# A change to a kernel

A Trainium2 kernel in raw Bass. Each change is traced through the code before it is run; then its result is given, and at the end why.

## The inputs

From the reference program:

~~~python
D_MODEL = 2048
BATCH = 1
SEQ = 256
DEPTH = 1
F32 = jnp.float32
MIX_WIDTH = D_MODEL
N_MIXERS = 4
GROUP_WIDTH = MIX_WIDTH // N_MIXERS
SWA_HEADS = 8
SWA_KV_HEADS = 2
SWA_HEAD_DIM = GROUP_WIDTH // SWA_HEADS
WINDOW = 128
SWA_BLOCK = 128
CONV_CH = GROUP_WIDTH
CONV_WIDTH = 31
MLA_HEADS = 4
MLA_Q_LORA = 512
MLA_KV_LORA = 256
MLA_NOPE = 128
MLA_ROPE = 64
MLA_V = GROUP_WIDTH // MLA_HEADS
MLA_QBLK = 128
ROPE_THETA = 10000.0
SSM_CH = GROUP_WIDTH
SSM_GROUP_IN = 16
SSM_GROUPS = SSM_CH // SSM_GROUP_IN
SSM_STATE = 64
DT_MIN = 0.001
DT_MAX = 0.1
REL_BUCKETS = 32
REL_MAX_DIST = 128
MEM_TOKENS = 256
XA_HEADS = 4
XA_HEAD_DIM = 128
N_EXPERT_GROUPS = 4
EXPERTS_PER_GROUP = 8
N_EXPERTS = N_EXPERT_GROUPS * EXPERTS_PER_GROUP
EXPERT_TOPK = 2
EXPERT_FF = 512
EXPERT_BLOCK = 256
NORM_EPS = 1e-6
NEG_INF = -1e30
IN_WIDTH = sum(IN_SPLITS)
kernel_name = 'hybrid_parallel_heads_hmoe_trunk'
~~~

The reference program's inputs, by name, type and shape:

~~~text
x: float32 [1, 256, 2048]
mem: float32 [1, 256, 2048]
rel_bias: float32 [32, 8]
ln_mix_g: float32 [1, 2048]
w_in: float32 [1, 2048, 3136]
swa_qn_g: float32 [1, 64]
swa_kn_g: float32 [1, 64]
swa_sinks: float32 [1, 8]
conv_dw_w: float32 [1, 31, 512]
conv_dw_b: float32 [1, 512]
conv_ln_g: float32 [1, 512]
conv_ln_b: float32 [1, 512]
conv_pw_w: float32 [1, 512, 512]
conv_pw_b: float32 [1, 512]
mla_qa_g: float32 [1, 512]
mla_kva_g: float32 [1, 256]
mla_wq_b: float32 [1, 512, 768]
mla_wkv_b: float32 [1, 256, 1024]
mla_qn_nope_g: float32 [1, 128]
mla_qn_rope_g: float32 [1, 64]
mla_kn_nope_g: float32 [1, 128]
mla_kn_rope_g: float32 [1, 64]
ssm_a_re: float32 [1, 32, 64]
ssm_a_im: float32 [1, 32, 64]
ssm_log_dt: float32 [1, 32]
ssm_b_re: float32 [1, 32, 64, 16]
ssm_b_im: float32 [1, 32, 64, 16]
ssm_c_re: float32 [1, 32, 16, 64]
ssm_c_im: float32 [1, 32, 16, 64]
ssm_d: float32 [1, 512]
ssm_glu_w: float32 [1, 512, 512]
ssm_glu_b: float32 [1, 512]
mix_out_g: float32 [1, 2048]
w_out: float32 [1, 2048, 2048]
ln_cross_g: float32 [1, 2048]
mem_ln_g: float32 [1, 2048]
xa_wq: float32 [1, 2048, 512]
xa_wk: float32 [1, 2048, 512]
xa_wv: float32 [1, 2048, 512]
xa_qn_g: float32 [1, 128]
xa_kn_g: float32 [1, 128]
xa_wo: float32 [1, 512, 2048]
ln_moe_g: float32 [1, 2048]
moe_w_group: float32 [1, 2048, 4]
moe_b_group: float32 [1, 4]
moe_w_expert: float32 [1, 2048, 32]
moe_b_expert: float32 [1, 32]
moe_w_gate: float32 [1, 32, 2048, 512]
moe_w_up: float32 [1, 32, 2048, 512]
moe_w_down: float32 [1, 32, 512, 2048]
~~~

## The kernel

This version passes the check below. Parts that the changes do not touch are left out, as marked.

~~~python
from contextlib import ExitStack
import numpy as np
import concourse.bass as bass
from concourse import mybir
F32 = mybir.dt.float32
F32R = mybir.dt.float32r
I32 = mybir.dt.int32
U32 = mybir.dt.uint32
ALU = mybir.AluOpType
ACT = mybir.ActivationFunctionType
AX = mybir.AxisListType
P = 128
T = 256
TT = T // P
D = 2048
# ... lines 16 to 29 left out
N_GROUPS, PER_GROUP = 4, 8
N_EXP = N_GROUPS * PER_GROUP
FF = 512
SLOTS = 32
COLS = 4
TABLE = 2 * T // SLOTS + 2
FIRST = 8
MAIN = FIRST + 1
PIECE = 2048
# ... lines 39 to 41 left out
WIDE = 2 * PIECE
PPE = 6
MOE_RING = 10
SLOT_ORDER = (3, 7, 9, 4, 8, 0, 1, 2, 5, 6)
# ... lines 46 to 48 left out
for _n, _w in (("ident", 128), ("eps", 1), ("ones", 128), ("ltri", 128), ("slot", 128), ("rev", 32), ("rev_group", 32),
# ... lines 50 to 57 left out
def constants():
# ... lines 59 to 62 left out
    put("ident", np.eye(P))
# ... lines 64 to 68 left out
    put("slot", np.arange(128)[None, :] % SLOTS + 1)
    put("rev", 64 - np.arange(N_EXP)[None, :])
    put("rev_group", 64 - (np.arange(N_EXP) // PER_GROUP)[None, :])
# ... lines 72 to 111 left out
TASK_NO = {name: i for i, name in enumerate(TASKS)}
# ... lines 113 to 128 left out
PIECE_NO = {key: i for i, key in enumerate(PIECES)}
NP = len(PIECES)
MAIN_ORDER = [SLOT_ORDER[(PPE * FIRST + k) % MOE_RING] for k in range(MOE_RING)]
LOOP_SLOTS = MAIN_ORDER[:PPE]
HEAD_PIECES = PPE * MAIN
HEAD_USES = [len([g for g in range(HEAD_PIECES) if SLOT_ORDER[g % MOE_RING] == i]) for i in range(MOE_RING)]
MAIN_PIECES = PPE * (N_EXP - MAIN)
FLOW = ("sel", "chosen_w", "x_rows", "x_rows_out", "x_cols", "x_cols_out", "pieces_done", "gu_out", "turned", "gate_th",
        "hid_part", "hid", "at_filled", "at_out", "y_out", "mixed", "added")
# ... lines 138 to 148 left out
TAPS = CONV_W * GC
SEMS = [
    "psum_filled", "psum_drained", "act_order", "dve_order", "pool_order",
    "row0_turned", "ident_in", "const_in", "front_const_in", "bias_in", "x_in0", "x_in1", "params_in", "state_in", "ssm_in", "gain_in", "rows_in", "mem_in", "mem1_in",
    "mem_gain_in", "cross_gain_in", "router_in", "dist_out", "band_in",
    "zeroed", "mean_sq", "root", "xn", "step_size", "lam_in", "lam_out", "ssm_lam", "ssm_b", "ssm_c", "scan_done",
    "conv_part", "conv_sum", "cq_n", "ckv_n", "mq_n", "mkv_n", "sq_n", "mem_sq", "mem_n", "gelu_in", "gelu_th", "gelu",
    "ml_max", "ml_exp", "ml_p", "sl_max", "sl_exp", "sl_p", "glu_o", "kx_n", "og_sq", "og_n", "conv_sq",
# ... lines 157 to 163 stand in the diff
    with ctx:
        def sb(name, shape, dt=F32, stack=ctx):
            return stack.enter_context(nc.sbuf_tensor(name, shape, dt))
        s = {n: ctx.enter_context(nc.semaphore(n)) for n in SEMS}
        head = {n: s[n] for n in FLOW}
        main = {n: ctx.enter_context(nc.semaphore(f"main_{n}")) for n in FLOW}
        main_in = [ctx.enter_context(nc.semaphore(f"main_in{i}")) for i in range(MOE_RING)]
        wide_in = [ctx.enter_context(nc.semaphore(f"wide_in{i}")) for i in range(MOE_RING)]
        slot_in = [ctx.enter_context(nc.semaphore(f"slot_in{i}")) for i in range(FRONT_RING)]
        bank = [ctx.enter_context(nc.psum_tensor(f"bank{i}", [P, 512], F32)) for i in range(8)]
# ... lines 174 to 178 left out
        ident = const("ident")
        X = sb("x_tok", [P, TT, D])
        ring = sb("ring", [P, RING * PIECE])
# ... lines 182 to 184 left out
        posm = sb("pos_masked", [P, TT, N_EXP])
        wgt = sb("token_weight", [P, TT, N_EXP])
# ... lines 187 to 213 left out
        scr = ring[:, FRONT_RING * PIECE:RING * PIECE]
# ... lines 215 to 268 left out
        late = sb("late_ring", [P, LATE * PIECE])
        YS = sb("y_slots", [P, 512])
        XGS = sb("x_slots", [P, 512])
        Y = sb("tokens_out", [P, TT, D])
        SEL = sb("select", [P, TT, SLOTS])
        GUS = sb("gate_up", [P, 256])
        XGT = sb("x_gathered", [P, 2, 4, COLS, SLOTS])
# ... lines 276 to 279 left out
        SWT = sb("weight_slots", [P, TT, P])
        TS = sb("token_columns", [P, 2 * TT])
        PD, RS = TS[:, 0:TT], TS[:, TT:2 * TT]
        RT = Y[:, 0, 0:1024]
        WR = Y[:, 0, 1024:1024 + KD * 36].rearrange("p (k n) -> p k n", k=KD)
        RB = Y[:, 1, :]
# ... lines 286 to 289 left out
        rows_bank, cols_bank, gu_bank, turn_bank = others[0:4]
        mix = others[4:7] + [bank[tab_at]]
        turned = turn_bank[:, 0:256].rearrange("p (t c) -> p t c", t=2)
# ... lines 293 to 312 left out
        in_w = inp["w_in"][0].rearrange("(p k) n -> p k n", k=KD)
        def piece_source(key):
# ... lines 315 to 318 left out
            if g in ("xv", "xk", "xq"):
                w = inp[{"xv": "xa_wv", "xk": "xa_wk", "xq": "xa_wq"}[g]][0]
                return w.rearrange("(p k) n -> p k n", k=KD)[:, 4 * q:4 * q + 4, :], 4, 512
            if g in ("glu", "pw"):
                w = inp[{"glu": "ssm_glu_w", "pw": "conv_pw_w"}[g]][0]
                return w.rearrange("(k p) n -> p k n", p=P), 4, 512
            if g == "wqb":
                w = inp["mla_wq_b"][0].rearrange("(p k) n -> p k n", k=4)
                return w[:, :, 384 * q:384 * q + 384], 4, 384
            if g == "wkvb":
                return inp["mla_wkv_b"][0].rearrange("(p k) n -> p k n", k=2), 2, 1024
            if g == "co":
                w = inp["xa_wo"][0].rearrange("(k p) n -> p k n", p=P)
                return w[:, :, 512 * q:512 * q + 512], 4, 512
            n = int(g[2:])
            w = inp["w_out"][0].rearrange("(k p) n -> p k n", p=P)
            return w[:, 4 * q:4 * q + 4, 512 * n:512 * n + 512], 4, 512
        def piece_view(key):
            _, k, n = piece_source(key)
            a = (PIECE_NO[key] % FRONT_RING) * PIECE
            return ring[:, a:a + k * n].rearrange("p (k n) -> p k n", k=k)
        def moe_source(e, q):
            if q < 4:
                w = inp["moe_w_up" if q % 2 else "moe_w_gate"][0].rearrange("e (p k) n -> p e k n", k=KD)
                return w[:, e, 8 * (q // 2):8 * (q // 2) + 8, :]
            w = inp["moe_w_down"][0].rearrange("e (h p k) n -> p e h k n", p=P, k=2)
            return w[:, e, q - 4, :, :]
        def moe_slot(i):
            if i < RING // 2:
                return ring[:, i * WIDE:i * WIDE + WIDE]
            a = (i - RING // 2) * WIDE
            return late[:, a:a + WIDE]
        def shape4(ap, q):
# ... lines 352 to 360 stand in the diff
            def sp_load(dst, src, sem):
                sp.dma_start(dst, src).then_inc(s[sem], 16)
            def expert(g):
                j, q, i = g // PPE, g % PPE, SLOT_ORDER[g % MOE_RING]
                sp.dma_start(shape4(moe_slot(i), q), moe_source(j, q)).then_inc(wide_in[i], 16)
            def first(*places):
                for place in places:
                    expert_half(SLOT_ORDER.index(place // 2), place % 2)
            def expert_half(g, h):
                j, q, i = g // PPE, g % PPE, SLOT_ORDER[g % MOE_RING]
                n = 4 if q < 4 else 1
                sp.dma_start(moe_slot(i)[:, PIECE * h:PIECE * h + PIECE].rearrange("p (k n) -> p k n", k=n),
                             moe_source(j, q)[:, n * h:n * h + n, :]).then_inc(wide_in[i], 16)
            sp.dma_start(X[:, 0, :], inp["x"][0, 0:P, :]).then_inc(s["x_in0"], 16)
            sp.dma_start(X[:, 1, :], inp["x"][0, P:T, :]).then_inc(s["x_in1"], 16)
            for i, key in enumerate(PIECES):
                if i >= FRONT_RING:
                    g, q = PIECES[i - FRONT_RING]
                    if g == "za" and q < 2:
                        sp.wait_ge(s["za_half"], 1)
                    elif g == "wo0" and q in WO_ORDER[0:2]:
                        sp.wait_ge(s["wo_half"], 1)
                    elif g in [f"wo{n}" for n in SEVEN]:
                        if q in (PAIRS[0][0], PAIRS[1][0]):
                            sp.wait_ge(s["wo_free"], SEVEN.index(int(g[2])) + 1)
# ... lines 386 to 391 left out
                if key == ("u", 3):
                    sp.dma_start(KF[:, :], const_d[:, N_KEPT:N_CONST]).then_inc(s["front_const_in"], 16)
                    for c, name in enumerate(("ssm_b_re", "ssm_b_im")):
                        sp_load(b_raw[:, c, :].rearrange("p (j i) -> p j i", i=16),
                             inp[name][0].rearrange("(j g) n i -> (g n) j i", g=2), "ssm_in")
                    for c, name in enumerate(("ssm_c_re", "ssm_c_im")):
                        sp_load(c_raw[:, c, 0:256].rearrange("p (j n) -> p j n", j=4),
                             inp[name][0].rearrange("(j g) o n -> (g o) j n", g=8), "ssm_in")
# ... lines 400 to 402 left out
                    sp.dma_start(XN[:, :], inp["mem"][0, 0:P, :]).then_inc(s["mem_in"], 16)
                    sp.dma_start(GB[:, :], inp["mem_ln_g"].to_broadcast([P, D])).then_inc(s["mem_gain_in"], 16)
                if key == ("cq", 0):
                    wait_filled(sp, "ssmC1")
                    sp.dma_start(XNO, inp["mem"][0, P:T, :]).then_inc(s["mem1_in"], 16)
# ... lines 408 to 413 left out
                if key == ("wo1", PAIRS[0][1]):
                    wait_filled(sp, "mo1")
                    sp.dma_start(GB2, inp["ln_cross_g"].to_broadcast([P, D])).then_inc(s["cross_gain_in"], 16)
                if key == ("co", 1):
                    wait_filled(sp, "wo3d")
                    for a, b, name in ((0, 4, "moe_w_group"), (4, 36, "moe_w_expert")):
                        sp.dma_start(WR[:, :, a:b], inp[name][0].rearrange("(k p) n -> p k n", p=P)).then_inc(
# ... lines 421 to 437 left out
            for h in range(2):
                if h == 0:
                    sp.wait_ge(s["quarter_done"], 1)
                else:
                    sp.wait_ge(head["pieces_done"], 2)
                for g in range(SPLIT):
                    expert_half(MOE_RING + g, h)
            for g in range(MOE_RING + SPLIT, HEAD_PIECES):
                sp.wait_ge(head["pieces_done"], g - MOE_RING + 1)
# ... lines 447 to 457 stand in the diff
                sp.wait_ge(head["pieces_done"], HEAD_PIECES - MOE_RING + g - PPE + 1)
                main_expert(g)
            sp.wait_ge(s["tables"], 1)
            n_reg = sp.value_load(n_blk[0:1, 0:1], min_val=2, max_val=TABLE)
            with sp.Fori(1, n_reg) as i:
                e = sp.value_load(blk_e[0:1, bass.ds(i, 1)], min_val=0, max_val=N_EXP - 1)
                for q in range(PPE):
                    sp.wait_ge(head["pieces_done"], tally(i, PPE, q + 1))
                    slot = LOOP_SLOTS[q]
                    sp.dma_start(moe_slot(slot).rearrange("p (e k n) -> p e k n", e=1, k=8 if q < 4 else 2),
                                 moe_source(bass.ds(e, 1), q)).then_inc(wide_in[slot], 16)
            for g in range(MOE_RING, MAIN_PIECES):
# ... lines 470 to 477 stand in the diff
            sp.wait_ge(s["stored"], 16 * TT * COLS)
        @block.gpsimd
        def _(pool):
            def load(dst, src, sem):
                pool.dma_start(dst, src).then_inc(s[sem], 16)
            load(VR[0:TAPS, 0:P], inp["conv_dw_w"][0].rearrange("w (k p) -> (w k) p", p=P), "params_in")
            for name, n in ROW_SIZE[:12]:
                load(VR[ROW[name]:ROW[name] + n, P:2 * P], inp[name][0].rearrange("(k p) -> k p", p=P), "params_in")
            for name in ("swa_qn_g", "swa_kn_g"):
                for i in range(2):
                    load(VR[ROW[name]:ROW[name] + 1, P + 64 * i:P + 64 * i + 64], inp[name], "params_in")
            load(VR[0:N_BUCKET, 256:264], inp["rel_bias"], "bias_in")
            load(VR[0:N_BUCKET + 1, 264:264 + BIAS_W], bucket_d, "bias_in")
            o = 0
            for name, n in (("swa_sinks", 8), ("mla_qn_rope_g", 64), ("mla_kn_rope_g", 64), ("moe_b_group", 4),
                            ("moe_b_expert", 32)):
                load(BC[:, o:o + n], inp[name].to_broadcast([P, n]), "rows_in")
                o += n
            load(GL[:, 0:4], inp["mla_qa_g"][0].rearrange("(p k) -> p k", k=4), "rows_in")
            load(GL[:, 4:6], inp["mla_kva_g"][0].rearrange("(p k) -> p k", k=2), "rows_in")
            load(GK[:, :], inp["ln_moe_g"][0].rearrange("(p k) -> p k", k=KD), "rows_in")
        @block.tensor
        def _(pe):
# ... lines 501 to 512 left out
            def transposes(name, ins, parts=P, cols=P):
                b = fill(name, cols=len(ins) * cols, parts=parts)
                for i, a in enumerate(ins):
                    mm = pe.transpose(b[:, cols * i:cols * i + cols], a, ident[0:a.shape[0], 0:a.shape[0]])
# ... lines 517 to 521 left out
            def token_major(name, pieces, lhs, tt, n, cols, at=0):
                b = fill(name, cols=cols)
                chunks = [(key, c) for key in pieces for c in range(piece_source(key)[1])]
                for i, (key, c) in enumerate(chunks):
# ... lines 526 to 531 left out
            def feature_major(name, pieces, rhs, first, n, between=None):
                if between is None:
# ... lines 534 to 538 left out
                for f in range(2):
                    if f and between is not None:
# ... lines 541 to 543 left out
                    for i, (key, c) in enumerate(chunks):
# ... lines 545 to 548 left out
                        if name == "za1" and f == 1 and i == 7:
                            mm.then_inc(s["za_half"], 1)
# ... lines 551 to 561 left out
            def c_products(half):
                b = fill(f"y{half}")
                for f in range(2):
                    pe.wait_ge(s["scan_done"], 4 * half + 2 * f + 2)
                    for q in range(4):
                        for c in range(2):
                            mm = pe.matmul(b[32 * q:32 * q + 32, T * f:T * f + T],
                                           CL[:, c, 2 * half + f, 32 * q:32 * q + 32], XS[:, c, 4 * f + q],
# ... lines 570 to 591 left out
            pe.transpose(b[:, 0:TAPS], VR[0:TAPS, 0:P], ident[0:TAPS, 0:TAPS])
            filled(pe.transpose(b[:, TAPS:TAPS + NROW], VR[0:NROW, P:2 * P], ident[0:NROW, 0:NROW]))
# ... lines 594 to 661 left out
            def window_scores(name, n, places):
# ... lines 663 to 666 left out
                for i, at in enumerate(places):
                    h = HEAD_AT[at]
                    r = slice(64 * (h % 2), 64 * (h % 2) + 64)
# ... lines 670 to 729 left out
            def latent_scores(name, n, heads):
                w = P * (n + 1)
                b = fill(name, cols=len(heads) * w)
                for i, h in enumerate(heads):
                    q = slice(P * n, P * n + P)
# ... lines 735 to 772 left out
            def mix_out(n, tt, places, b):
                for i in places:
# ... lines 775 to 780 left out
                    if tt == 1 and i == 1:
                        mm.then_inc(s["wo_half"], 1)
# ... lines 783 to 787 left out
            def mix_out_seven(n):
# ... lines 789 to 792 left out
                def weights(side, half):
                    def chunk(j):
# ... lines 795 to 797 left out
                        return piece_view(key)[:, j % 4, T * half:T * half + T]
                    return chunk
                def sums(w, need):
                    def chunk(j):
                        if j % 4 == 0:
                            pe.wait_ge(s["wo_s"], 8 * at + 4 * (j // 4) + need)
                        return w[:, j, :]
                    return chunk
                def thirds(j):
                    if j % 4 == 0:
                        pe.wait_ge(s["wo_s"], 8 * at + 4 * (j // 4) + 3)
# ... lines 809 to 814 left out
                pe.wait_ge(s["wo_t"], 8)
                filled(product(a[:, T:2 * T], turned_sum(1), sums(s2, 2)))
                if n < 3:
                    product(d[:, T:2 * T], turned_sum(2), thirds).then_inc(s["wo_free"], 1)
                pe.wait_ge(s["wo_s"], 8 * at + 8)
                filled(product(b[:, T:2 * T], turned_sum(3), weights(1, 1)))
                filled(product(c[:, 0:T], turned_sum(0), sums(s1, 1)))
                if n == 3:
                    product(d[:, T:2 * T], turned_sum(2), thirds).then_inc(s["wo_free"], 1)
# ... lines 824 to 839 left out
            def cross_query(half):
                b = bank[TASK_NO["xq1"] % 8]
                for q in (2 * half, 2 * half + 1):
# ... lines 843 to 933 left out
            def gather(f, b, tts=range(TT)):
                for tt in tts:
                    pe.wait_ge(f["sel"], tally(b, 2, tt + 1))
                    for c in range(COLS):
                        mm = pe.matmul(rows_bank[SLOTS * c:SLOTS * c + SLOTS, :], SEL[:, tt, :],
# ... lines 939 to 942 left out
            def keep_busy(n):
                for _ in range(n):
                    pe.matmul(gu_bank[:, 0:256], ident, X[:, 0, 0:256], start=True, stop=True)
# ... lines 946 to 954 left out
            def turn_rows(f, b):
                pe.wait_ge(f["x_rows_out"], tally(b, 1, 1))
                for k in range(4):
                    mm = pe.transpose(cols_bank[:, P * k:P * k + P], XGS[:, P * k:P * k + P], ident)
                mm.then_inc(f["x_cols"], 1)
            def gate_up(f, b, i, at, arrived_at, slots):
                if i == 0:
                    pe.wait_ge(f["x_cols_out"], tally(b, 1, 1))
                    pe.wait_ge(f["gu_out"], tally(b, 1, 0))
                if i % 2 == 0:
                    for slot in slots:
                        pe.wait_ge(*arrived_at(slot))
                pieces = [moe_slot(slot) for slot in slots]
                for k in range(4 * i, 4 * i + 4):
                    for c in range(COLS):
                        a = FF * (k % 8) + 256 * (c % 2)
                        mm = pe.matmul(gu_bank[SLOTS * c:SLOTS * c + SLOTS, 0:256], XGT[:, at, k % 4, k // 4, :],
                                       pieces[c // 2][:, a:a + 256], start=k == 0, stop=k == KD - 1)
                if f is head and isinstance(b, int) and b + i == 0:
                    mm.then_inc(s["quarter_done"], 1)
                if i % 2:
                    mm.then_inc(f["pieces_done"], 2)
            def turn_weights(f, b):
                pe.wait_ge(f["chosen_w"], tally(b, 2, 2))
                pe.wait_ge(f["hid"], tally(b, 1, 0))
                for tt in range(TT):
                    mm = pe.transpose(turn_bank[:, 256 + P * tt:256 + P * tt + P], SW[:, tt, :], ident)
                mm.then_inc(f["at_filled"], 1)
            def turn_hidden(f, b):
                pe.wait_ge(f["at_out"], tally(b, 1, 1))
                pe.wait_ge(f["gu_out"], tally(b, 1, 1))
                for t in range(2):
                    mm = pe.transpose(turn_bank[:, P * t:P * t + P], GUS[:, :].rearrange("p (f t) -> p t f", t=2)[:, t, :], ident)
                mm.then_inc(f["turned"], 1)
            def hidden_chunk(k):
                return HID[:, k % 2, SLOTS * (k // 2):SLOTS * (k // 2) + SLOTS]
            def down(f, b, arrived_at, slots):
                pe.wait_ge(f["hid"], tally(b, 1, 1))
                for k in range(4):
                    if k % 2 == 0:
                        pe.wait_ge(*arrived_at(slots[k // 2]))
                    w = moe_slot(slots[k // 2])[:, PIECE * (k % 2):PIECE * (k % 2) + PIECE]
                    for c in range(COLS):
                        mm = pe.matmul(rows_bank[SLOTS * c:SLOTS * c + SLOTS, :], hidden_chunk(k),
                                       w[:, 512 * c:512 * c + 512], start=k == 0, stop=k == 3)
                    if k % 2:
                        mm.then_inc(f["pieces_done"], 1)
            def combine(f, b, tt):
                if tt == 0:
                    pe.wait_ge(f["y_out"], tally(b, 1, 1))
                    pe.wait_ge(f["at_out"], tally(b, 1, 1))
                pe.wait_ge(f["added"], tally(b, 2, tt))
                for c in range(COLS):
# ... lines 1008 to 1039 stand in the diff
            turn_rows(head, 0)
            keep_busy(1)
            def arrived_first(g):
                slot = SLOT_ORDER[g % MOE_RING]
                return wide_in[slot], 16 * (g // MOE_RING + 2) + (16 if g >= MOE_RING and g % MOE_RING < SPLIT else 0)
            def straight(f, j, last, place, arrived_at):
                if f is head and j == 0:
                    for i in range(3):
# ... lines 1048 to 1051 left out
                        gate_up(f, j, i, 0, arrived_at, place[2 * (i // 2):2 * (i // 2) + 2])
                    gather(f, 1)
                    turn_weights(f, j)
                    gate_up(f, j, 3, 0, arrived_at, place[2:4])
                    turn_rows(f, 1)
                    turn_hidden(f, j)
                    return
                gate_up(f, j, 0, j % 2, arrived_at, place[0:2])
                if f is head and j == 1:
                    wait_task(pe, "tab")
# ... lines 1062 to 1067 stand in the diff
                if j < last:
                    turn_rows(f, j + 1)
                if j:
                    combine(f, j - 1, 1)
                turn_weights(f, j)
                gate_up(f, j, 3, j % 2, arrived_at, place[2:4])
                turn_hidden(f, j)
            for j in range(FIRST):
                place = [SLOT_ORDER[(PPE * j + q) % MOE_RING] for q in range(PPE)]
                def arrived_head(slot, j=j, place=place):
                    return arrived_first(PPE * j + place.index(slot))
                straight(head, j, FIRST - 1, place, arrived_head)
                down(head, j, arrived_head, place[4:6])
            for tt in range(TT):
                combine(head, FIRST - 1, tt)
            n_reg = pe.value_load(n_blk[0:1, 0:1], min_val=2, max_val=TABLE)
            with pe.Fori(1, n_reg) as i:
                def arrived_late(slot):
                    return wide_in[slot], i * 16 + 16 * HEAD_USES[slot] + (16 if slot in SLOT_ORDER[:SPLIT] else 0)
                gather(head, i)
                turn_rows(head, i)
                for n in range(4):
                    if n == 3:
                        turn_weights(head, i)
                    gate_up(head, i, n, 1, arrived_late, LOOP_SLOTS[2 * (n // 2):2 * (n // 2) + 2])
                turn_hidden(head, i)
                down(head, i, arrived_late, LOOP_SLOTS[4:6])
                for tt in range(TT):
                    combine(head, i, tt)
            pe.wait_ge(head["added"], tally(n_reg, 2, 0))
            gather(main, 0)
            turn_rows(main, 0)
            last = N_EXP - MAIN - 1
            for j in range(last + 1):
                place = [MAIN_ORDER[(PPE * j + q) % MOE_RING] for q in range(PPE)]
                def arrived_main(slot, j=j, place=place):
                    if j == 0:
                        return wide_in[slot], n_reg * 16 + 16 * HEAD_USES[slot] + (16 if slot in SLOT_ORDER[:SPLIT] else 0)
                    g = PPE * j + place.index(slot)
                    uses = len([a for a in range(PPE, g + 1) if a % MOE_RING == g % MOE_RING])
                    return main_in[slot], 16 * uses + (16 if g >= MAIN_PIECES - 2 else 0)
# ... lines 1109 to 1119 stand in the diff
            task = [0]
            act.dma_start(K[:, 0:N_FIRST], const_d[:, 0:N_FIRST]).then_inc(s["ident_in"], 16)
            act.dma_start(GM[:, :], inp["ln_mix_g"][0].rearrange("(p k) -> p k", k=KD)).then_inc(s["gain_in"], 16)
            for r, name in enumerate(("ssm_a_re", "ssm_a_im")):
                act.dma_start(SR[:, r, :], inp[name][0].rearrange("(j g) n -> j (g n)", g=2)).then_inc(s["state_in"], 16)
            act.dma_start(SM[0:SSM_TILES, 0:2], inp["ssm_log_dt"][0].rearrange("(j g) -> j g", g=2)).then_inc(
                s["state_in"], 16)
            def drain(name, dst, view=None, cols=512, parts=P, func=ACT.Copy, scale=1.0, bias=None):
# ... lines 1128 to 1130 left out
                src = src if view is None else view(src)
                task[0] += 1
                if bias is None:
# ... lines 1134 to 1137 left out
            def drain_parts(name, parts):
# ... lines 1139 to 1142 left out
                for i, (dst, src, kw) in enumerate(parts):
# ... lines 1144 to 1177 left out
            for q in range(4):
                act.wait_ge(s["psum_filled"], q + 1)
                for k in range(4):
                    nc.scalar.activation(HT[:, 4 * q + k, 0:P], bank[q][:, P * k:P * k + P], ACT.Copy,
# ... lines 1182 to 1243 left out
            for tt in range(TT):
                drain_parts(f"cqT{tt}", [(CQT[:, k, P * tt:P * tt + P], lambda b, k=k: b[:, P * k:P * k + P],
                                          dict(func=ACT.Copy, scale=GL[:, k:k + 1])) for k in range(4)])
            drain_parts("ckvT", [(CKVT[:, k, :], lambda b, k=k: b[:, T * k:T * k + T],
                                  dict(func=ACT.Copy, scale=GL[:, 4 + k:5 + k])) for k in range(2)])
# ... lines 1249 to 1317 left out
            act.wait_ge(s["row0_mixed"], 1)
# ... lines 1319 to 1343 left out
            def quarter_square(n, c):
                wait_task(act, f"co{c}{n}")
                st.link(nc.scalar.activation(XGS[:, :], X[:, n, 512 * c:512 * c + 512], ACT.Square,
# ... lines 1347 to 1395 left out
            def drain_rows(f, b):
                act.wait_ge(f["x_rows"], tally(b, 1, 1))
                act.wait_ge(f["x_cols"], tally(b, 1, 0))
                nc.scalar.activation(XGS[:, :], rows_bank[:, :], ACT.Copy).then_inc(f["x_rows_out"], 1)
            def block_middle(f, b):
                act.wait_ge(f["at_filled"], tally(b, 1, 1))
                act.wait_ge(f["mixed"], tally(b, 2, 0))
                nc.scalar.activation(flat(SWT[:, :, :]), turn_bank[:, 256:512], ACT.Copy).then_inc(f["at_out"], 1)
                act.wait_ge(f["pieces_done"], tally(b, PPE, 4))
                nc.scalar.activation(GUS[:, :], gu_bank[:, 0:256], ACT.Copy).then_inc(f["gu_out"], 1)
                act.wait_ge(f["turned"], tally(b, 1, 1))
                nc.scalar.activation(TH[:, :, :], gate_t, ACT.Tanh, scale=0.5).then_inc(f["gate_th"], 1)
            def block_end(f, b):
                act.wait_ge(f["pieces_done"], tally(b, PPE, PPE))
                nc.scalar.activation(YS[:, :], rows_bank[:, :], ACT.Copy).then_inc(f["y_out"], 1)
# ... lines 1411 to 1422 left out
                block_middle(head, i)
                block_end(head, i)
            act.wait_ge(head["mixed"], tally(n_reg, 2, 0))
            drain_rows(main, 0)
            last = N_EXP - MAIN - 1
            for j in range(last + 1):
                if j < last:
                    drain_rows(main, j + 1)
# ... lines 1431 to 1443 stand in the diff
            link = st.link
            v = nc.vector
            def bc(ap, shape):
                return ap.to_broadcast(shape)
            def rsqrt(r):
                a, y, w = (SM[:, o:o + r] for o in (160, 176, 192))
                link(v.tensor_scalar(w.bitcast(I32), a.bitcast(I32), 1, None, ALU.arith_shift_right))
                link(v.tensor_scalar(y.bitcast(I32), w.bitcast(I32), -1.0, float(0x5F3759DF), ALU.mult, ALU.add))
# ... lines 1452 to 1456 left out
            def root_column(at, rest=None):
                a, y, w = SM[:, 160:161], SM[:, 176:177], SM[:, 192:193]
                if rest is None:
# ... lines 1460 to 1563 left out
            for c, part in enumerate((cos1, sin1)):
# ... lines 1565 to 1570 left out
            for half in range(2):
                r = mag[:, HALF * half:HALF * half + HALF].unsqueeze(2)
                for c in range(2):
                    link(v.tensor_copy(DECAY[:, half, c], bc(r, [P, HALF, CHUNK])))
                link(v.memset(DECAY[:, half, :, :, 0], 0.0))
# ... lines 1576 to 1580 left out
            def turn_states(half, g, out, back, sem=None):
                sh = [P, 4, CHUNKS, CHUNK]
                tiles = slice(HALF * half + 4 * g, HALF * half + 4 * g + 4)
# ... lines 1584 to 1592 left out
            def scan_half(half):
                tiles = slice(HALF * half, HALF * half + HALF)
                for g in range(2):
                    wait_task(dve, f"bu{HALF * half + 4 * g + 3}")
                    turn_states(half, g, ALU.add, ALU.subtract)
                decay = DECAY[:, half].rearrange("p c j k -> p (c j k)")
# ... lines 1599 to 1606 left out
                for g in range(2):
                    turn_states(half, g, ALU.subtract, ALU.add, "scan_done")
# ... lines 1609 to 1700 left out
            def group_square(g, squares, total=None):
                o = OT[:, 4 * g:4 * g + 4, :]
                link(v.tensor_tensor(squares, o, o, ALU.mult), None if total is not None else "og_sq")
                if total is not None:
# ... lines 1705 to 1740 left out
            def row_maximum(scores, n, w, base, sem, sink=None):
                m, neg = SM[:, 208:208 + n], SM[:, 224 + base:224 + base + n]
                link(v.tensor_reduce(m, scores.rearrange("p (h w) -> p h w", w=w), AX.X, ALU.max))
                if sink is not None:
# ... lines 1745 to 1802 left out
            def row_sums(pair):
                hi, lo = (OT[:, 4 * q:4 * q + 4, :] for q in PAIRS[pair])
                t1, t2, t3, t4 = (WT[:, i, 4 * pair:4 * pair + 4, :] for i in range(4))
                link(v.tensor_tensor(t1, hi[:, :, P:T], lo[:, :, P:T], ALU.add), "wo_t")
                link(v.tensor_tensor(t2, t1, hi[:, :, 0:P], ALU.subtract), "wo_t")
                link(v.tensor_tensor(t3, hi[:, :, 0:P], hi[:, :, P:T], ALU.subtract), "wo_t")
                link(v.tensor_tensor(t4, lo[:, :, 0:P], t2, ALU.subtract), "wo_t")
            def weight_sums(n, pair, which):
                hi, lo = (piece_view((f"wo{n}", q)) for q in PAIRS[pair])
                s1, s2, s4 = (w[:, 4 * pair:4 * pair + 4, :] for w in WS[n])
                if which == 0:
# ... lines 1814 to 1816 left out
                    link(v.tensor_tensor(s1, hi[:, :, T:2 * T], hi[:, :, 0:T], ALU.subtract), "wo_s")
                    link(v.tensor_tensor(s2, lo[:, :, T:2 * T], s1, ALU.subtract), "wo_s")
                else:
                    link(v.tensor_tensor(hi[:, :, T:2 * T], lo[:, :, T:2 * T], hi[:, :, T:2 * T], ALU.subtract), "wo_s")
                    link(v.tensor_tensor(s4, lo[:, :, 0:T], s2, ALU.subtract), "wo_s")
# ... lines 1822 to 1831 left out
            def add_first(n):
# ... lines 1833 to 1835 left out
                v.tensor_tensor(x0, x0, b[:, :], ALU.add).then_inc(s["wo_add"], 1)
                v.tensor_tensor(halves(x1), halves(x1), twice(b[:, 0:T]), ALU.add).then_inc(s["wo_add"], 1)
                dve.wait_ge(s["wo_add"], at + 1)
                v.tensor_tensor(x01, x01, b[:, 0:T], ALU.add).then_inc(s["wo_add"], 1)
                dve.wait_ge(s["wo_add"], at + 2)
                v.tensor_tensor(halves(x1), halves(x1), twice(b[:, T:2 * T]), ALU.add).then_inc(s["psum_drained"], 1)
            def add_row(n):
# ... lines 1843 to 1845 left out
                dve.wait_ge(s["wo_add"], at + 3)
# ... lines 1847 to 1849 left out
                v.tensor_tensor(x, x, c[:, 0:T], ALU.add).then_inc(s["row0_mixed" if n == 3 else "wo_add"], 1)
                x = tokens(n, 1, T, 2 * T)
                v.tensor_tensor(x, x, c[:, 0:T], ALU.add).then_inc(s["psum_drained"], 1)
            def add_last(n):
                b = part_filled(f"wo{n}d")
                at = 5 * SEVEN.index(n) + 4
                if n < 3:
                    dve.wait_ge(s["wo_add"], at)
                    at += 1
                x1, x = tokens(n, 1, 0, 2 * T), tokens(n, 1, 0, T)
                v.tensor_tensor(x1, x1, b[:, :], ALU.add).then_inc(s["wo_add"], 1)
                dve.wait_ge(s["wo_add"], at)
# ... lines 1862 to 1909 left out
            place = [16]
            def take(n):
                place[0] += n
                return RB[:, place[0] - n:place[0]]
# ... lines 1914 to 1920 left out
            def choose(tt):
                groups, experts = RL[:, tt, 0:4], RL[:, tt, 4:36]
                g_top, g_at = first_best(groups, N_GROUPS)
                in_g, rest = take(N_EXP), take(N_EXP)
                link(v.tensor_scalar(in_g, const("rev_group"), g_at, NEG, ALU.not_equal, ALU.mult))
                link(v.tensor_tensor(in_g, in_g, experts, ALU.add))
                tops, marks = [], [take(N_EXP) for _ in range(2)]
                for k, x in enumerate((in_g, rest)):
                    top, at = first_best(x, N_EXP)
# ... lines 1930 to 1945 left out
            def token_weights(tt, marks):
                dve.wait_ge(s["g_exp"], 2 * tt + 2)
                part = RB[:, 8 * tt:8 * tt + 8]
                p1, w2, t = take(1), take(1), take(N_EXP)
# ... lines 1950 to 1955 left out
            slot = const("slot")
            def select(f, b, e, tt):
                if b:
                    dve.wait_ge(f["x_rows"], b)
                v.tensor_scalar(SEL[:, tt, :], slot[:, 0:SLOTS], posm[:, tt, e:e + 1], RS[:, tt:tt + 1],
                                ALU.is_equal, ALU.mult).then_inc(f["sel"], 1)
            def weigh(f, b, e):
                if b:
                    dve.wait_ge(f["at_filled"], b)
                for tt in range(TT):
                    v.tensor_scalar(SW[:, tt, :], slot, posm[:, tt, e:e + 1], wgt[:, tt, e:e + 1], ALU.is_equal,
# ... lines 1967 to 2005 left out
            gain = bc(GK[:, :].rearrange("p (c k) -> p k c", c=COLS).unsqueeze(3), [P, 4, COLS, SLOTS])
            def drain_cols(f, b, at):
                dve.wait_ge(f["x_cols"], tally(b, 1, 1))
                v.tensor_tensor(XGT[:, at, :, :, :], cols_bank[:, :].rearrange("p (k c s) -> p k c s", k=4, c=COLS), gain,
# ... lines 2010 to 2013 left out
            nb, cum = take(N_EXP), take(N_EXP)
            link(v.tensor_scalar(nb, cnt, float(SLOTS), None, ALU.is_gt))
            for m in range(2, T // SLOTS):
                link(v.scalar_tensor_tensor(nb, cnt, float(m * SLOTS), nb, ALU.is_gt, ALU.add))
            link(v.tensor_tensor_scan(cum, const("ones")[:, 0:N_EXP], nb, 0.0, ALU.mult, ALU.add))
            link(v.tensor_scalar(n_blk[:, :], cum[0:1, N_EXP - 1:N_EXP], 2.0, None, ALU.add))
            be, before, after, started = take(1), take(1), take(1), take(N_EXP)
            link(v.tensor_scalar(started, cum, const("extra"), None, ALU.is_le))
            link(v.tensor_reduce(be, started, AX.X, ALU.add))
            link(v.tensor_scalar(after, be, float(N_EXP), float(MAIN - N_EXP), ALU.is_ge, ALU.mult))
# ... lines 2024 to 2029 left out
            assert place[0] <= D
            link(v.tensor_scalar(RT[:, 360:360 + TABLE], ident[:, 0:TABLE], be, None, ALU.mult))
            link(v.tensor_scalar(RT[:, 360 + TABLE:360 + 2 * TABLE], ident[:, 0:TABLE], before, None, ALU.mult),
                 "columns")
            wait_task(dve, "tab")
            link(v.tensor_scalar(blk_e[:, :], RT[0:1, 480:480 + TABLE], float(N_EXP - 1), None, ALU.min))
            link(v.tensor_scalar(off[:, :], RT[:, 480 + TABLE:480 + 2 * TABLE], float(SLOTS), None, ALU.mult), "tables")
# ... lines 2037 to 2041 left out
            def add(f, b, tt, first=False):
                dve.wait_ge(f["mixed"], tally(b, 2, tt + 1))
                for c in range(COLS):
                    y = Y[:, tt, 512 * c:512 * c + 512]
                    x = X[:, tt, 512 * c:512 * c + 512] if first else y
                    ins = v.tensor_tensor(y, x, mix[c][:, :], ALU.add)
                ins.then_inc(f["added"], 1)
# ... lines 2049 to 2064 left out
            with dve.Fori(1, n_reg) as i:
                e = dve.value_load(blk_e[0:1, bass.ds(i - 1, 1)], min_val=0, max_val=N_EXP - 1)
# ... lines 2067 to 2069 left out
                for tt in range(TT):
                    v.tensor_scalar(PD[:, tt:tt + 1], posm[:, tt, bass.ds(e, 1)], at, None,
                                    ALU.subtract).then_inc(s["over_part"], 1)
                dve.wait_ge(s["over_part"], i * 2)
                for tt in range(TT):
                    v.tensor_scalar(SEL[:, tt, :], slot[:, 0:SLOTS], PD[:, tt:tt + 1], RS[:, tt:tt + 1], ALU.is_equal,
                                    ALU.mult).then_inc(head["sel"], 1)
                for tt in range(TT):
                    v.tensor_scalar(SW[:, tt, :], slot, PD[:, tt:tt + 1], wgt[:, tt, bass.ds(e, 1)], ALU.is_equal,
# ... lines 2079 to 2085 left out
            for tt in range(TT):
                select(main, 0, MAIN, tt)
            weigh(main, 0, MAIN)
            drain_cols(main, 0, 0)
            last = N_EXP - MAIN - 1
            for j in range(last + 1):
                if j < last:
                    for tt in range(TT):
                        select(main, j + 1, MAIN + j + 1, tt)
                if j:
                    add(main, j - 1, 0)
                if j < last:
                    drain_cols(main, j + 1, (j + 1) % 2)
                if j:
                    add(main, j - 1, 1)
# ... lines 2101 to 2110 stand in the diff
        'ssm_b_re', 'ssm_b_im', 'ssm_c_re', 'ssm_c_im', 'ssm_d', 'ssm_glu_w', 'ssm_glu_b', 'mix_out_g', 'w_out',
        'ln_cross_g', 'mem_ln_g', 'xa_wq', 'xa_wk', 'xa_wv', 'xa_qn_g', 'xa_kn_g', 'xa_wo', 'ln_moe_g',
        'moe_w_group', 'moe_b_group', 'moe_w_expert', 'moe_b_expert', 'moe_w_gate', 'moe_w_up', 'moe_w_down']
def kernel(**inputs):
    import concourse.bacc as _bacc
    from concourse.bass_utils import run_bass_kernel_spmd as _run
    nc = _bacc.Bacc("TRN2", target_bir_lowering=False, num_devices=1)
    arrays, args = {}, {}
# ... lines 2119 to 2130 left out
~~~

## The check

Each version is built for the chip and then run in the instruction-level simulator with its race detector on. The run must end, and the outputs must be finite and agree with the reference within bounds. A version can fail by a data race, a semaphore race, a deadlock, NaN or inf, wrong values, a read of memory that it has not written, or a refusal by the build. The simulator fills memory that was never written with NaN and refuses most reads of bytes that still belong to an earlier tile.

## Change 1, to the kernel above

~~~diff
--- before.py
+++ after.py
@@ -157,7 +157,7 @@
     "conv_y", "conv_th", "conv_z", "c_sq", "c_n", "qx_n", "xl_max", "xl_exp", "xl_p", "m_sq", "m_scale", "router_w", "g_parts",
     "g_exp", "choice", "columns", "tables", "sink_in", "sel", "chosen_w", "x_rows", "x_rows_out", "x_cols", "x_cols_out",
     "pieces_done", "gu_out", "turned", "gate_th", "hid_part", "hid", "at_filled", "at_out", "y_out", "mixed", "added",
-    "za_half", "wo_half", "wo_t", "wo_s", "wo_free", "wo_add", "row0_mixed", "over_part", "quarter_done", "last_down", "last_out", "last_mixed", "last_added", "last_copied", "stored",
+    "za_half", "tail_in", "wo_half", "wo_t", "wo_s", "wo_free", "wo_add", "row0_mixed", "over_part", "quarter_done", "last_down", "last_out", "last_mixed", "last_added", "last_copied", "stored",
 ]
 def trunk(nc, inp, const_d, bucket_d, out):
     ctx = ExitStack()
@@ -352,9 +352,9 @@
             return ap.rearrange("p (k n) -> p k n", k=8 if q < 4 else 2)
         def tally(b, per, more):
             return per * b + more if isinstance(b, int) else b * per + (per * (FIRST - 1) + more)
-        last_rows = [rows_bank, turn_bank]
-        last_y = [YS, XGS]
-        last_kept = [cols_bank, gu_bank]
+        last_rows = [rows_bank, turn_bank, rows_bank]
+        last_y = [YS, XGS, YS]
+        last_kept = {2: [cols_bank, gu_bank], 3: [mix[0], mix[1]]}
         block = ctx.enter_context(nc.Block())
         @block.sync
         def _(sp):
@@ -447,11 +447,19 @@
                 expert(g)
             def main_expert(g):
                 j, q, i = MAIN + g // PPE, g % PPE, MAIN_ORDER[g % MOE_RING]
-                if j == N_EXP - 1 and q >= 4:
+                if j == N_EXP - 1 and q == 4:
                     w = inp["moe_w_down"][0].rearrange("e (h p k) n -> p e h k n", p=P, k=2)
                     for h in range(2):
                         sp.dma_start(moe_slot(i)[:, PIECE * h:PIECE * h + PIECE].rearrange("p (k n) -> p k n", k=2),
-                                     w[:, j, h, :, 1024 * (q - 4):1024 * (q - 4) + 1024]).then_inc(main_in[i], 16)
+                                     w[:, j, h, :, 0:1024]).then_inc(main_in[i], 16)
+                elif j == N_EXP - 1 and q == 5:
+                    w = inp["moe_w_down"][0].rearrange("e (h p k) n -> p e h k n", p=P, k=2)
+                    for c in range(2):
+                        for h in range(2):
+                            a = PIECE * c + PIECE // 2 * h
+                            sp.dma_start(moe_slot(i)[:, a:a + PIECE // 2].rearrange("p (k n) -> p k n", k=2),
+                                         w[:, j, h, :, 1024 + 512 * c:1536 + 512 * c]).then_inc(
+                                             s["tail_in"] if c else main_in[i], 16)
                 else:
                     sp.dma_start(shape4(moe_slot(i), q), moe_source(j, q)).then_inc(main_in[i], 16)
             for g in range(PPE, MOE_RING):
@@ -470,8 +478,8 @@
                 sp.wait_ge(main["pieces_done"], g - MOE_RING + 1)
                 main_expert(g)
             for name, n, tt, c in (("last_added", 1, 0, 0), ("last_added", 2, 0, 1), ("last_added", 3, 1, 0),
-                                   ("last_added", 4, 1, 1), ("last_added", 5, 0, 2), ("last_copied", 1, 1, 2),
-                                   ("last_added", 6, 0, 3), ("last_copied", 2, 1, 3)):
+                                   ("last_added", 4, 1, 1), ("last_copied", 1, 0, 2), ("last_copied", 2, 1, 2),
+                                   ("last_copied", 3, 1, 3), ("last_added", 5, 0, 3)):
                 sp.wait_ge(s[name], n)
                 sp.dma_start(out[0, P * tt:P * tt + P, 512 * c:512 * c + 512],
                              Y[:, tt, 512 * c:512 * c + 512]).then_inc(s["stored"], 16)
@@ -1008,32 +1016,49 @@
                     r = slice(SLOTS * c, SLOTS * c + SLOTS)
                     mm = pe.matmul(mix[c][:, :], SWT[r, tt, :], YS[r, :], start=True, stop=True)
                 mm.then_inc(f["mixed"], 1)
-            def last_down(h, arrived_at, slot):
-                if h == 0:
+            def last_down(n, arrived_at, slot):
+                if n == 0:
                     pe.wait_ge(main["hid"], N_EXP - MAIN)
-                pe.wait_ge(*arrived_at(slot))
-                w = moe_slot(slot).rearrange("p (k n) -> p k n", k=4)
-                for k in range(2):
-                    for c in range(2):
-                        for half in range(2):
-                            r = SLOTS * (2 * c + half)
-                            mm = pe.matmul(last_rows[h][r:r + SLOTS, :], hidden_chunk(2 * half + k),
-                                           w[:, 2 * half + k, 512 * c:512 * c + 512], start=k == 0, stop=k == 1)
+                if n == 2:
+                    pe.wait_ge(s["tail_in"], 32)
+                else:
+                    pe.wait_ge(*arrived_at(slot))
+                if n == 0:
+                    w = moe_slot(slot).rearrange("p (k n) -> p k n", k=4)
+                    for k in range(2):
+                        for c in range(2):
+                            for half in range(2):
+                                r = SLOTS * (2 * c + half)
+                                mm = pe.matmul(last_rows[0][r:r + SLOTS, :], hidden_chunk(2 * half + k),
+                                               w[:, 2 * half + k, 512 * c:512 * c + 512], start=k == 0, stop=k == 1)
+                else:
+                    if n == 2:
+                        pe.wait_ge(s["last_out"], 1)
+                    w = moe_slot(slot)[:, PIECE * (n - 1):PIECE * n].rearrange("p (k n) -> p k n", k=4)
+                    for k in range(4):
+                        mm = pe.matmul(last_rows[n][SLOTS * k:SLOTS * k + SLOTS, :], hidden_chunk(k), w[:, k, :],
+                                       start=True, stop=True)
                 mm.then_inc(s["last_down"], 1)
-            def keep_token_columns():
-                pe.wait_ge(main["added"], 2 * (N_EXP - MAIN - 1))
-                for c in range(2):
-                    pe.matmul(last_kept[c][:, :], ident, Y[:, 1, 512 * (2 + c):512 * (2 + c) + 512], start=True, stop=False)
-            def last_combine(h):
-                pe.wait_ge(s["last_out"], h + 1)
+            def keep_token_columns(c):
+                if c == 2:
+                    pe.wait_ge(main["added"], 2 * (N_EXP - MAIN - 1))
+                else:
+                    pe.wait_ge(s["last_added"], 2)
                 for tt in range(TT):
-                    if h == 1 and tt == 0:
-                        pe.wait_ge(s["last_added"], 2)
-                    for c in range(2):
-                        r = slice(2 * SLOTS * c, 2 * SLOTS * c + 2 * SLOTS)
-                        kept = h == 1 and tt == 1
-                        b = last_kept[c] if kept else mix[TT * tt + c]
-                        pe.matmul(b[:, :], SWT[r, tt, :], last_y[h][r, :], start=not kept,
+                    if c == 2 or tt == 1:
+                        pe.matmul(last_kept[c][tt][:, :], ident, Y[:, tt, 512 * c:512 * c + 512], start=True, stop=False)
+            def last_combine(n):
+                pe.wait_ge(s["last_out"], n + 1)
+                for tt in range(TT):
+                    if n == 0:
+                        for c in range(2):
+                            r = slice(2 * SLOTS * c, 2 * SLOTS * c + 2 * SLOTS)
+                            pe.matmul(mix[2 * c + tt][:, :], SWT[r, tt, :], last_y[0][r, :], start=True,
+                                      stop=True).then_inc(s["last_mixed"], 1)
+                    else:
+                        kept = n == 1 or tt == 1
+                        b = last_kept[n + 1][tt]
+                        pe.matmul(b[:, :], SWT[:, tt, :], last_y[n][:, :], start=not kept,
                                   stop=True).then_inc(s["last_mixed"], 1)
             gather(head, 0, (1,))
             keep_busy(1)
@@ -1062,6 +1087,13 @@
                 if j:
                     combine(f, j - 1, 0)
                 gate_up(f, j, 1, j % 2, arrived_at, place[0:2])
+                if f is main and j == last:
+                    combine(f, j - 1, 1)
+                    turn_weights(f, j)
+                    gate_up(f, j, 2, j % 2, arrived_at, place[2:4])
+                    gate_up(f, j, 3, j % 2, arrived_at, place[2:4])
+                    turn_hidden(f, j)
+                    return
                 if j < last:
                     gather(f, j + 1)
                 gate_up(f, j, 2, j % 2, arrived_at, place[2:4])
@@ -1109,11 +1141,14 @@
                 straight(main, j, last, place, arrived_main)
                 if j < last:
                     down(main, j, arrived_main, place[4:6])
-            keep_token_columns()
-            for h in range(2):
-                last_down(h, arrived_main, place[4 + h])
-            for h in range(2):
-                last_combine(h)
+            keep_token_columns(2)
+            last_down(0, arrived_main, place[4])
+            last_down(1, arrived_main, place[5])
+            last_combine(0)
+            last_combine(1)
+            keep_token_columns(3)
+            last_down(2, arrived_main, place[5])
+            last_combine(2)
         @block.scalar
         def _(act):
             st = Steps(act, "act_order")
@@ -1431,13 +1466,21 @@
                 block_middle(main, j)
                 if j < last:
                     block_end(main, j)
-            for h in range(2):
-                act.wait_ge(s["last_down"], h + 1)
-                nc.scalar.activation(last_y[h][:, :], last_rows[h][:, :], ACT.Copy).then_inc(s["last_out"], 1)
-            for c in range(2):
-                act.wait_ge(s["last_mixed"], 3 * TT + c + 1)
-                nc.scalar.activation(Y[:, 1, 512 * (2 + c):512 * (2 + c) + 512], last_kept[c][:, :],
+            def last_rows_out(n):
+                act.wait_ge(s["last_down"], n + 1)
+                if n == 2:
+                    act.wait_ge(s["last_mixed"], 4)
+                nc.scalar.activation(last_y[n][:, :], last_rows[n][:, :], ACT.Copy).then_inc(s["last_out"], 1)
+            def last_copy(c, tt, mixed):
+                act.wait_ge(s["last_mixed"], mixed)
+                nc.scalar.activation(Y[:, tt, 512 * c:512 * c + 512], last_kept[c][tt][:, :],
                                      ACT.Copy).then_inc(s["last_copied"], 1)
+            last_rows_out(0)
+            last_rows_out(1)
+            last_copy(2, 0, 5)
+            last_copy(2, 1, 6)
+            last_rows_out(2)
+            last_copy(3, 1, 8)
         @block.vector
         def _(dve):
             st = Steps(dve, "dve_order")
@@ -2101,10 +2144,11 @@
                 hidden(main, j)
                 if j < last:
                     weigh(main, j + 1, MAIN + j + 1)
-            for n, (tt, c) in enumerate(((0, 0), (0, 1), (1, 0), (1, 1), (0, 2), (0, 3))):
-                dve.wait_ge(s["last_mixed"], n + 1)
+            for n, (tt, c) in enumerate(((0, 0), (0, 1), (1, 0), (1, 1), (0, 3))):
+                dve.wait_ge(s["last_mixed"], n + 1 if c < 2 else 7)
                 y = Y[:, tt, 512 * c:512 * c + 512]
-                v.tensor_tensor(y, y, mix[TT * tt + c % 2][:, :], ALU.add).then_inc(s["last_added"], 1)
+                b = mix[2 * c + tt] if c < 2 else last_kept[3][0]
+                v.tensor_tensor(y, y, b[:, :], ALU.add).then_inc(s["last_added"], 1)
 _INS = ['x', 'mem', 'rel_bias', 'ln_mix_g', 'w_in', 'swa_qn_g', 'swa_kn_g', 'swa_sinks', 'conv_dw_w', 'conv_dw_b',
         'conv_ln_g', 'conv_ln_b', 'conv_pw_w', 'conv_pw_b', 'mla_qa_g', 'mla_kva_g', 'mla_wq_b', 'mla_wkv_b',
         'mla_qn_nope_g', 'mla_qn_rope_g', 'mla_kn_nope_g', 'mla_kn_rope_g', 'ssm_a_re', 'ssm_a_im', 'ssm_log_dt',
~~~

### Trace

1. The hunks, in order.
 - SEMS: gains `tail_in`.
 - `last_rows` becomes rows_bank, turn_bank, rows_bank. `last_y` becomes YS, XGS, YS. `last_kept` becomes a dict: 2 gives cols_bank and gu_bank, 3 gives mix[0] and mix[1].
 - sync `main_expert`: the last expert's piece q=5 is split into four DMAs. Those of c=0 count on `main_in[i]`, those of c=1 on `tail_in`.
 - Store list: new order of (tt, c) and new counts on `last_added` and `last_copied`.
 - PE `last_down`: three stages, with columns 0:1024, 1024:1536 and 1536:2048.
 - `keep_token_columns(c)` and `last_combine(n)`: new banks and waits.
 - `straight`: an early-return branch for the last main expert.
 - PE tail: keep 2, down 0, down 1, combine 0, combine 1, keep 3, down 2, combine 2.
 - ACT tail: `last_rows_out` and `last_copy`.
 - DVE tail: five adds, reading `mix[2 * c + tt]` or `last_kept[3][0]`.

2. Loading q=5. `a = PIECE * c + PIECE // 2 * h` gives 0, 1024, 2048, 3072, each 1024 elements, filling the 4096-wide slot exactly. The source `w[:, j, h, :, 1024 + 512 * c:1536 + 512 * c]` is [128, 2, 512], which matches the destination. Is the count on `main_in[i]` still right? `arrived_main` returns `16 * uses + (16 if g >= MAIN_PIECES - 2 else 0)`, so two increments of 16 are expected for this use. The c=0 pair gives them. `tail_in` receives 2 × 16 and is waited at 32, its full total, so no partial count can satisfy it. Both close.

3. Layout in `last_down`. For n=1 the view is `moe_slot(slot)[:, 0:2048]`, with k=4 and n=512. Chunk 2h+k sits at 1024h + 512k, matching the load. For n=2 the slice is 2048:4096, the c=1 half, covered by `tail_in`. Each k goes to its own 32 partitions with `start=True, stop=True`, so the bank holds four partial sums in four quadrants. `SWT[:, tt, :]` contracts all 128 rows. Are the weights repeated per 32 rows? `put("slot", np.arange(128)[None, :] % SLOTS + 1)` repeats them, and `combine` uses each 32-row slice alone. The four partials therefore sum correctly. Each lhsT/rhs contraction is 128 deep, and each output is 512 fp32, one bank.

4. The early branch in `straight`, j = 22 (N_EXP - MAIN = 23, last = 22). It runs combine(21, 1), turn_weights(22), gate_up 2, gate_up 3, turn_hidden(22). Could an earlier wait cycle? combine(21, 1) needs `added` ≥ 43, which is DVE's add(21, 0). That add follows combine(21, 0), already issued. turn_weights needs `chosen_w` from weigh(22), issued in DVE's trip 21, and `hid` ≥ 22 from hidden(21). Neither depends on gate_up 2 or 3. ACT's block_middle(22) waits `at_filled`, `mixed` ≥ 44, then `pieces_done`, which come from PE without needing ACT in between, and last `turned`, for which PE's turn_hidden(22) waits `at_out` and `gu_out`, both raised by ACT before that wait. No cycle appears.

5. `keep_token_columns(2)`. It waits `main["added"], 2 * (N_EXP - MAIN - 1)` = 44, so DVE has made all adds for j = 0 to 21. That frees all four mix banks and makes Y final up to the last expert. cols_bank was last read by drain_cols(22), ordered by `x_cols_out` before gate_up. gu_bank was last read by the GUS copy, ordered by `gu_out` in turn_hidden. Both targets are free. The start=True matmul covers all 512 columns and 128 partitions, and combine(1) accumulates with start=False, as the Trainium skill's PSUM page requires.

6. rows_bank and YS reuse. down(2) waits `last_out` ≥ 1, when ACT's copy of rows_bank is complete. ACT overwrites YS for n=2 only after `last_down` ≥ 3 and `last_mixed` ≥ 4, the end of combine(0)'s four reads of YS. XGS was last read by turn_rows(22) on PE, before `last_down` could reach 2. These close.

7. Mix banks in combine(0), written out from `mix[2 * c + tt]` with tt outer and c inner:
 - last_mixed 1: tt 0, c 0, mix[0]
 - last_mixed 2: tt 0, c 1, mix[2]
 - last_mixed 3: tt 1, c 0, mix[1]
 - last_mixed 4: tt 1, c 1, mix[3]
 DVE's adds run (0,0), (0,1), (1,0), (1,1), (0,3) and wait 1, 2, 3, 4, 7. They read mix[0], mix[2], mix[1], mix[3], then mix[0]. The bank and count agree on each producer-to-consumer edge.

8. Reuse of mix[1]. `keep_token_columns(3)` takes the branch `pe.wait_ge(s["last_added"], 2)`. With c=3 only tt=1 passes `if c == 2 or tt == 1`, so PE writes `last_kept[3][1]`, which is mix[1], with start=True. Which adds does `last_added` ≥ 2 cover? By step 7 they are the reads of mix[0] and mix[2]. The read of mix[1] is the third add, which raises `last_added` to 3. Does another wait cover it? PE's earlier waits in the tail are `hid`, `main_in`, and `last_out` ≥ 1 and ≥ 2. ACT raises `last_out` after waiting only `last_down` for n = 0 and 1, so no DVE progress past the second add reaches PE. The write to mix[1] is unordered with DVE's third add.

9. Timing of that pair. Once add 2 completes, DVE may begin add 3 on mix[1], `last_mixed` 3 being already available. The same increment releases PE's 512-column matmul into mix[1]. The Trainium skill's PSUM page says a TensorE write and a VectorE read of one bank and quadrant at the same time raise PSUM_COLLISION, and nothing arbitrates. If the write lands first, add 3 would also take token columns in place of expert output.

10. Remaining places. combine(2) for tt=0 writes mix[0] with start=True; its reader was add 1, covered by the wait of 2. DVE's fifth add waits 7, the tt=0 matmul of combine(2). Copies wait 5, 6 and 8, matching their matmuls. Stores wait `last_copied` 1, 2, 3 for (0,2), (1,2), (1,3), and `last_added` 5 for (0,3), all eight blocks once. Each semaphore there has one producing engine. No further fault appears.

11. Weighing. The load split, the layout, the early return and the store counts hold. The one fault is PE's overwrite of mix[1] behind a threshold that counts reads of mix[0] and mix[2]. The missing order exists on every schedule, and the two accesses are released by the same event, so the race detector should report a PSUM conflict before values are compared. The forecast is a data race.

Verdict before the run: it fails with a data race (chance of passing: 4 in 100).

### Result

The version failed with a data race.

~~~text
PsumBankConflict: PSUM bank conflict (core 0): PE WRITE(bank2) and the earlier DVE READ(bank2) both use PSUM bank 2, partitions 0-31, and nothing orders them: the earlier instruction is DVE instruction #1277 and engine PE is only synchronized with DVE instructions through #1276.
Prior Instruction I-9733 : DVE TensorTensor wait:S[last_mixed]>=3 out=[dt.float32@tokens_out_set+2048:[[4096, 128], [1, 512]]] in=[dt.float32@tokens_out_set+2048:[[4096, 128], [1, 512]], dt.float32@bank2_set:[[512, 128], [1, 512]]] op=AluOpType.add  update:S[last_added]++1
Current Instruction I-6354 :  PE Matmult wait:S[last_added]>=2 out=[dt.float32@bank2_set:[[512, 128], [1, 512]]] in=[dt.float32@tokens_out_set+3584:[[4096, 128], [1, 512]], dt.float32@consts_set:[[579, 128], [1, 128]]] start_tensor_calc=True stop_tensor_calc=False tile_size=(128, 128) tile_position=(0, 0) 
~~~

## Trying a fix

Step 8 of the trace found this fault: the PE write waiting `last_added` >= 2 is `keep_token_columns(3)` on `mix[1]`, bank 2, and DVE's read waiting `last_mixed` >= 3 is the third add. A repair must make PE wait for that add's own increment, 3.

~~~diff
--- before.py
+++ after.py
@@ -1044,5 +1044,5 @@
                     pe.wait_ge(main["added"], 2 * (N_EXP - MAIN - 1))
                 else:
-                    pe.wait_ge(s["last_added"], 2)
+                    pe.wait_ge(s["last_added"], 3)
                 for tt in range(TT):
                     if c == 2 or tt == 1:
~~~

The third add raises `last_added` to 3 only after reading `mix[1]`, so the write now follows it; the first add's read of `mix[0]` stays covered too. The third add needs only `last_mixed` 3, which `last_combine(0)` raises earlier on PE, so the higher count closes no cycle. The remaining risk is a second fault that the first one hid, in the rows bank, the kept banks or left-out lines; the printed waits there look complete. Chance of passing: 93 in 100.

The patched version passed the check.

The pass confirms that the missing order was the one after the third add's read of `mix[1]`, and that waiting for three adds closes no cycle in the simulator; the patched version was not run on a chip. It is a cure: the added count is exactly that read's increment. PE now issues the token-column matmul, and all that follows it in PE's queue, only after the third add. Pointing `last_kept[3][1]` at `mix[2]`, which the second add frees, would also mend it by the printed code, so the sentence before the patch that a repair "must make PE wait" for the third increment is too strict.

## Why change 1 failed

A wait on a count orders the increments that it counts and nothing later, so a threshold by itself protects a bank only if the bank's reader raises one of them or is ordered before one of them. The kernel before the change used the same threshold, but its `mix[TT * tt + c]` made the first two adds read `mix[0]` and `mix[1]`, the banks rewritten next. The printed code shows that the order is missing. A chip is exposed too; not run.

The trace in hindsight. The forecast was right. Step 8 decided it, by setting the read order of step 7 against the threshold. Step 8 also holds a false list: "PE's earlier waits in the tail are `hid`, `main_in`, and `last_out`". `keep_token_columns(2)` waits `main["added"]` at 2 × 22 = 44 as well. That is a DVE wait, but it ends before the five tail adds, so the finding stands. Step 11 is wrong that "the two accesses are released by the same event": the message shows the add waiting for `last_mixed` 3 and the matmul for `last_added` 2. The order is missing all the same. Step 5 rests partly on left-out lines: the increment of `x_cols_out` in `drain_cols` is not printed. The result confirms the bank and the add. The patched version, which differs from the failing one only in that threshold, shows that the load split, the early return and the store counts together pass the simulator; no run tested them singly.

To carry over. When a change renumbers which PSUM bank each product goes to, list the banks in the order in which the reader drains them, and check that some wait before each rewrite covers the read of the bank being rewritten.
